# A change to a kernel

A Trainium2 kernel in Tile for eight cores. Each change is traced through the code before it is run; then its result is given, and at the end why.

## The inputs

From the reference program:

~~~python
D_MODEL = 1024
BATCH = 1
SEQ = 1024
DEPTH = 1
HEAD_DIM = 64
MIX_WIDTH = D_MODEL
A_HEADS = (MIX_WIDTH // 2) // HEAD_DIM
A_KV_HEADS = 2
A_GROUP = A_HEADS // A_KV_HEADS
B_HEADS = (MIX_WIDTH // 2) // HEAD_DIM
WINDOW = 128
BLOCK = 128
D_FF = 4 * D_MODEL
EPS = 1e-6
A_Q_W = A_HEADS * HEAD_DIM
A_KV_W = A_KV_HEADS * HEAD_DIM
B_W = B_HEADS * HEAD_DIM
IN_SPLITS = tuple(np.cumsum([A_Q_W, A_KV_W, A_KV_W, B_W, B_W, B_W]).tolist())
IN_WIDTH = A_Q_W + 2 * A_KV_W + 3 * B_W + B_HEADS
kernel_name = "hybrid_swa_sinks_fox_sqrelu"
_drawn_inputs = setup_float32
def setup_float32(seed: int = 0) -> dict:
    key = jax.random.key(0)
    ks = jax.random.split(key, 14)
    f32 = jnp.float32
    x = jax.random.normal(ks[0], (BATCH, SEQ, D_MODEL), f32)
    attn_norm_g = 1.0 + 0.02 * jax.random.normal(ks[1], (D_MODEL,), f32)
    w_in = jax.random.normal(ks[2], (D_MODEL, IN_WIDTH), f32) * D_MODEL ** -0.5
    b_forget = 2.0 + 0.5 * jax.random.normal(ks[3], (B_HEADS,), f32)
    q_norm_a = 1.0 + 0.02 * jax.random.normal(ks[4], (HEAD_DIM,), f32)
    k_norm_a = 1.0 + 0.02 * jax.random.normal(ks[5], (HEAD_DIM,), f32)
    sink_logits = 0.5 * jax.random.normal(ks[6], (A_HEADS,), f32)
    q_norm_b = 1.0 + 0.02 * jax.random.normal(ks[7], (HEAD_DIM,), f32)
    k_norm_b = 1.0 + 0.02 * jax.random.normal(ks[8], (HEAD_DIM,), f32)
    w_out = jax.random.normal(ks[9], (MIX_WIDTH, D_MODEL), f32) * MIX_WIDTH ** -0.5
    mlp_norm_g = 1.0 + 0.02 * jax.random.normal(ks[10], (D_MODEL,), f32)
    w_up = jax.random.normal(ks[11], (D_MODEL, D_FF), f32) * D_MODEL ** -0.5
    w_down = jax.random.normal(ks[12], (D_FF, D_MODEL), f32) * D_FF ** -0.5
    return {"x": x, "attn_norm_g": attn_norm_g, "w_in": w_in, "b_forget": b_forget,
            "q_norm_a": q_norm_a, "k_norm_a": k_norm_a, "sink_logits": sink_logits,
            "q_norm_b": q_norm_b, "k_norm_b": k_norm_b, "w_out": w_out,
            "mlp_norm_g": mlp_norm_g, "w_up": w_up, "w_down": w_down}
def setup_float32(seed=0):
    import zlib
    import numpy as np
    out = dict(_drawn_inputs(seed))
    spreads = {}
    factors = {'attn_norm_g': 4.898,
     'q_norm_a': 8.0,
     'k_norm_a': 8.0,
     'q_norm_b': 8.0,
     'k_norm_b': 8.0,
     'mlp_norm_g': 8.97,
     'sink_logits': 8.0}
    for name, (base, spread) in spreads.items():
        noise = np.random.default_rng([zlib.crc32(name.encode()), seed]).standard_normal(out[name].shape)
        drawn = base * np.exp(spread * noise) if base else spread * noise
        out[name] = __import__('jax').numpy.asarray(drawn.astype(out[name].dtype))
    for name, factor in factors.items():
        out[name] = (out[name] * factor).astype(out[name].dtype)
    return out
def setup_inputs():
    return {k: jnp.asarray(v).astype(jnp.bfloat16) for k, v in setup_float32(0).items()}
~~~

## The kernel

This version passes the check below.

~~~python
import ml_dtypes
import numpy as np
import concourse.bass as bass
import concourse.tile as tile
from concourse import mybir
from concourse.kernels.custom_comms.operand import DstId, get_peer_info, remote_transfer
from concourse.libnrt import PhysicalAddress, logical_to_physical_core_id
F32 = mybir.dt.float32
BF = mybir.dt.bfloat16
FP = mybir.dt.float16
ALU = mybir.AluOpType
ACT = mybir.ActivationFunctionType
AX = mybir.AxisListType
P = 128
NB = 8
GROUPS = [list(range(8))]
TG = [(0, 3), (3, 8)]
NEG = -1.0e30
EPS = 1e-6
MANUAL = {mybir.EngineType.PE, mybir.EngineType.Activation, mybir.EngineType.DVE, mybir.EngineType.Pool}
def input_shard_spec():
    return {}
def core_on_chip(arm, r):
    lg = arm.logical - arm.logical % 8 + r
    return PhysicalAddress.from_phys(logical_to_physical_core_id(lg, arm.node_id_4), node_id=arm.node_id_4)
def split_mask(mask):
    bits = [1 << b for b in range(16) if mask >> b & 1]
    n = len(bits) // 8
    return [sum(bits[g * n : (g + 1) * n]) for g in range(8)]
def tables():
    q = np.arange(P)[:, None]
    k = np.arange(P)[None, :]
    ident = np.eye(P, dtype=np.float32)
    causal = np.where(k <= q, 0.0, NEG).astype(np.float32)
    tri = (q <= k).astype(np.float32)
    ones = np.ones((P, P), np.float32)
    cst = np.concatenate([ident, causal, causal.T, tri, ones], 1)
    ab = np.zeros((8, P, 4 * P), np.float32)
    for h in range(8):
        s = 2.0 ** -(h + 1)
        diag = np.where(k <= q, -s * (q - k), NEG)
        prev = np.where(k > q, -s * (q + P - k), NEG)
        ab[h] = np.concatenate([prev, diag, prev.T, diag.T], 1)
    return cst.astype(ml_dtypes.bfloat16), ab.astype(ml_dtypes.bfloat16)
def kernel(tc, ins, outs):
    nc = tc.nc
    pid_s = nc.sync.partition_id()
    pid_g = nc.gpsimd.partition_id()
    pid_a = nc.scalar.partition_id()
    cst_np, ab_np = tables()
    cst_d = nc.inline_tensor(cst_np, name="cst_tab")
    ab_d = nc.inline_tensor(ab_np, name="ab_tab")
    x = ins["x"][0]
    w_in = ins["w_in"].rearrange("(c p) e -> p c e", p=P)
    w_out = ins["w_out"]
    w_up = ins["w_up"].rearrange("(c p) e -> p c e", p=P)
    w_down = ins["w_down"].rearrange("(c p) e -> p c e", p=P)
    out = outs[0][0]
    nc.scalar.preload_act_table_set("natural_log_exp_and_others")
    from contextlib import ExitStack
    with ExitStack() as st:
        cp = st.enter_context(tc.sbuf_pool(name="const", bufs=1))
        wp = st.enter_context(tc.sbuf_pool(name="wts", bufs=1))
        sp = st.enter_context(tc.sbuf_pool(name="work", bufs=2))
        ps = st.enter_context(tc.psum_pool(name="ps", bufs=1))
        xlo = wp.tile([P, 4, 1024], BF, name="xlo", tag="xlo")
        xhi = wp.tile([P, 4, 1024], BF, name="xhi", tag="wd1_2")
        xT = [(xlo if i < 4 else xhi)[:, i % 4, :].rearrange("p (c t) -> p c t", c=8) for i in range(NB)]
        sqs = [wp.tile([P, 4, 1024], BF, name=f"sqs{k}", tag=f"wd1_{k}") for k in range(2)]
        x0 = cp.tile([P, 1024], BF, name="x0")
        cst = cp.tile([P, 5 * P], BF, name="cst")
        wraw = wp.tile([P, 8, 512], BF, name="wraw", tag="wd1_3")
        g1r = cp.tile([8, P], BF, name="g1r")
        nc.sync.dma_start(out=x0[:], in_=x[0:P, :])
        nc.scalar.dma_start(out=cst[:, 0:P], in_=cst_d[:, 0:P])
        nc.scalar.dma_start(out=g1r[:], in_=ins["attn_norm_g"].rearrange("(c p) -> c p", p=P))
        wslot = wraw[:, :, 0:384].rearrange("p c (g u e) -> p c g u e", g=3, u=2)
        def wload(eng, pid, c0, g, u):
            col = (768 + 512 * g + pid * 64) if u == 0 else (pid * 64 if g == 0 else 384 + 128 * g + (pid // 4) * 64)
            cs = slice(c0, c0 + 4)
            eng.dma_start(out=wslot[:, cs, g, u, :], in_=w_in[:, cs, bass.ds(col, 64)])
        for c0, g in ((0, 0), (0, 1), (4, 0), (4, 1), (4, 2)):
            wload(nc.sync, pid_s, c0, g, 0)
        for c0, g in ((0, 0), (0, 1), (4, 0), (4, 1)):
            wload(nc.scalar, pid_a, c0, g, 1)
        wload(nc.gpsimd, pid_g, 0, 2, 0)
        wload(nc.gpsimd, pid_g, 0, 2, 1)
        nc.gpsimd.dma_start(out=wraw[:, :, 384:385], in_=w_in[:, :, bass.ds(2304 + pid_g, 1)])
        wload(nc.gpsimd, pid_g, 4, 2, 1)
        nc.sync.dma_start_transpose(out=xT[1], in_=x[P : 2 * P, :])
        sb = cp.tile([P, 2], BF, name="sb")
        for o, n in enumerate(("sink_logits", "b_forget")):
            nc.sync.dma_start(
                out=sb[:, o : o + 1],
                in_=ins[n][bass.ds(pid_s, 1)].rearrange("(o f) -> o f", o=1).broadcast_to([P, 1]),
            )
        gq = cp.tile([P, 4, 64], BF, name="gq")
        for o, n in enumerate(("q_norm_b", "q_norm_a", "k_norm_b", "k_norm_a")):
            nc.gpsimd.dma_start(
                out=gq[:, o, :], in_=ins[n].rearrange("(o f) -> o f", o=1).broadcast_to([P, 64])
            )
        nc.sync.dma_start_transpose(out=xT[2], in_=x[2 * P : 3 * P, :])
        nc.sync.dma_start(out=cst[:, P:], in_=cst_d[:, P:])
        abm = cp.tile([P, 4 * P], BF, name="abm")
        nc.sync.dma_start(out=abm[:], in_=ab_d[bass.ds(pid_s, 1), :, :].rearrange("o p f -> (o p) f"))
        g2r = cp.tile([8, P], BF, name="g2r")
        wo = wp.tile([P, 8, 1024], BF, name="wo")
        def load_wo(j):
            for z in range(2):
                nc.sync.dma_start(
                    out=wo[64 * z : 64 * z + 64, 2 * j : 2 * j + 2, :],
                    in_=w_out[z * 512 + j * 128 : z * 512 + (j + 1) * 128, :].rearrange("(r p) e -> p r e", p=64),
                )
        for i in range(3, NB):
            nc.sync.dma_start_transpose(out=xT[i], in_=x[i * P : (i + 1) * P, :])
            if i >= 4:
                load_wo(i - 4)
        nc.sync.dma_start(out=g2r[:], in_=ins["mlp_norm_g"].rearrange("(c p) -> c p", p=P))
        xown = cp.tile([P, 1024], BF, name="xown")
        nc.sync.dma_start(
            out=xown[:],
            in_=x.rearrange("(i r a) d -> r i a d", i=8, r=8)[bass.ds(pid_s, 1)].rearrange("o i a d -> (o i) a d"),
        )
        wu = [wp.tile([P, 8, 512], BF, name=f"wu{j}", tag=f"wu{j}") for j in range(8)]
        for j in range(8):
            n = 2 if j < 3 else 1
            for c in range(0, 8, n):
                nc.sync.dma_start(
                    out=wu[j][:, c : c + n, :], in_=w_up[:, c : c + n, j * 512 : (j + 1) * 512]
                )
        wd = [[wp.tile([P, 8, 512], BF, name=f"wd{h}_{j}", tag=f"wd{h}_{j}") for j in range(4)] for h in range(2)]
        def load_wd(h):
            for j in range(4):
                for c in range(8):
                    nc.sync.dma_start(
                        out=wd[h][j][:, c : c + 1, :],
                        in_=w_down[:, j * 8 + c : j * 8 + c + 1, h * 512 : (h + 1) * 512],
                    )
        load_wd(0)
        man = tc.manual_schedule(engines=MANUAL)
        st.enter_context(man)
        epsb = cp.tile([P, 1], F32, name="epsb")
        nc.vector.memset(epsb[:], EPS)
        onesb = cp.tile([P, 1], BF, name="onesb")
        nc.vector.memset(onesb[:], 1.0)
        qkT = cp.tile([P, 4, 1024], FP, name="qkT")
        vab = cp.tile([P, NB, 2, 65], BF, name="vab")
        nc.vector.memset(vab[:, :, :, 64:65], 1.0)
        tsrc = [cp.tile([P, 4, P], FP, name=f"tsrc{i}") for i in range(3)]
        maug = [cp.tile([P, 2, P], FP, name=f"maug{i}") for i in range(2)]
        es = [cp.tile([P, 2], F32, name=f"es{i}") for i in range(2)]
        for i in range(3):
            nc.vector.memset(tsrc[i][:], 0.0)
            nc.vector.memset(tsrc[i][:, 2:4, 64:65], 64.0)
            nc.vector.memset(tsrc[i][:, 0:1, 65:67], 64.0)
        for i in range(2):
            nc.vector.memset(maug[i][:], 0.0)
            nc.vector.memset(es[i][:], 0.0)
        spsum = cp.tile([P, 1], F32, name="spsum")
        nc.vector.memset(spsum[:], 0.0)
        idb = cst[:, 0:P]
        idf = cp.tile([P, P], FP, name="idf")
        nc.vector.tensor_copy(idf[:], idb)
        g1f = cp.tile([P, 8], F32, name="g1f")
        g1p = ps.tile([P, 8], BF, name="g1p", tag="tq")
        nc.tensor.transpose(g1p[:], g1r[:], idb[0:8, 0:8])
        nc.vector.tensor_copy(g1f[:], g1p[:])
        win = cp.tile([P, 8, 385], FP, name="win", tag="win")
        def scale_win(cs):
            for c in cs:
                if c % 4 < 3:
                    nc.vector.tensor_scalar(
                        out=win[:, c, :], in0=wraw[:, c, 0:385], scalar1=g1f[:, c : c + 1], scalar2=None, op0=ALU.mult
                    )
                else:
                    nc.scalar.activation(
                        out=win[:, c, :], in_=wraw[:, c, 0:385], func=ACT.Copy, scale=g1f[:, c : c + 1]
                    )
        recv = [cp.tile([16 * (b - a), 8, P], BF, name=f"recv{g}") for g, (a, b) in enumerate(TG)]
        S = {}
        R = {}
        def T0():
            tp = ps.tile([P, 8, P], BF, name="tp", tag="tp")
            for c in range(8):
                nc.tensor.transpose(tp[:, c, :], x0[:, c * P : (c + 1) * P], idb)
            warm = ps.tile([P, 4, P], BF, name="warm", tag="tq")
            for k in range(40):
                nc.tensor.transpose(warm[:, k % 4, :], idb, idb)
            nc.vector.tensor_copy(xT[0], tp[:])
        def Tsq(i):
            R["sqx", i] = sqx = sqs[i // 4][:, i % 4, :].rearrange("p (c t) -> p c t", c=8)
            (nc.vector if i < 6 else nc.gpsimd).tensor_tensor(out=sqx, in0=xT[i], in1=xT[i], op=ALU.mult)
        def J(i, lo=0, hi=8):
            if lo == 0:
                S[i] = dict(pj=ps.tile([P, 512], F32, name="pj", tag="tp" if i % 2 else "pj"))
            pj = S[i]["pj"]
            for c in range(lo, hi):
                nc.tensor.matmul(pj[:, 0:385], xT[i][:, c, :], win[:, c, :], start=(c == 0), stop=(c == 7))
            if hi == 8:
                sqx = R["sqx", i]
                for c in range(8):
                    nc.tensor.matmul(pj[:, 385:386], sqx[:, c, :], onesb[:], start=(c == 0), stop=(c == 7))
        def N1(i):
            b = S[i]
            b["pjs"] = pj = sp.tile([P, 386], F32, name="pjs")
            nc.scalar.copy(pj[:], b["pj"][:, 0:386])
        def N1b(i):
            b = S[i]
            pj = b["pjs"]
            b["r"] = r = sp.tile([P, 1], F32, name="r")
            nc.scalar.activation(out=r[:], in_=pj[:, 385:386], func=ACT.Ln, scale=1.0 / 1024, bias=epsb[:])
            yield
            b["sq"] = sq = sp.tile([P, 256], F32, name="sq")
            nc.scalar.activation(out=sq[:], in_=pj[:, 0:256], func=ACT.Square)
            yield
            nc.scalar.activation(out=r[:], in_=r[:], func=ACT.Exp, scale=-0.5)
            b["pg"] = pg = sp.tile([P, 256], F32, name="pg")
            nc.gpsimd.tensor_tensor(out=pg[:], in0=pj[:, 0:256], in1=gain[:], op=ALU.mult)
            if i < 4 or i == 7:
                VB(i)
            yield
        def VB(i):
            nc.gpsimd.tensor_scalar(
                out=vab[:, i, :, 0:64], in0=S[i]["pjs"][:, 256:384].rearrange("p (g d) -> p g d", g=2),
                scalar1=S[i]["r"][:], scalar2=None, op0=ALU.mult,
            )
        def A1(i):
            b = S[i]
            b["z"] = z = sp.tile([P, 1], F32, name="z")
            nc.scalar.activation(
                out=z[:], in_=b["pjs"][:, 384:385], func=ACT.Identity, scale=b["r"][:], bias=R["sbf"][:, 1:2]
            )
            yield
            b["a"] = a = sp.tile([P, 1], F32, name="a")
            nc.scalar.activation(out=a[:], in_=z[:], func=ACT.Abs)
            yield
            nc.scalar.activation(out=a[:], in_=a[:], func=ACT.Exp, scale=-1.0)
            yield
            nc.scalar.activation(out=a[:], in_=a[:], func=ACT.Ln, bias=1.0)
        def N2(i):
            b = S[i]
            pj = b["pjs"]
            b["v"] = v = sp.tile([P, 1], F32, name="v")
            nc.vector.tensor_scalar(
                out=v[:], in0=pj[:, 385:386], scalar1=64 * EPS / 1024, scalar2=64 * EPS * EPS,
                op0=ALU.mult, op1=ALU.add,
            )
            yield
            b["rs"] = rs = sp.tile([P, 4], F32, name="rs")
            nc.vector.tensor_reduce(
                out=rs[:], in_=b["sq"][:].rearrange("p (g d) -> p g d", g=4), axis=AX.X, op=ALU.add
            )
        def N3(i):
            b = S[i]
            rs = b["rs"]
            nc.scalar.activation(out=rs[:], in_=rs[:], func=ACT.Ln, bias=b["v"][:])
            nc.scalar.activation(out=rs[:], in_=rs[:], func=ACT.Exp, scale=-0.5)
        def TS(i):
            b = S[i]
            rs = b["rs"]
            nc.vector.tensor_tensor(
                out=tsrc[i % 3][:, :, 0:64],
                in0=b["pg"][:].rearrange("p (g d) -> p g d", g=4),
                in1=rs[:].unsqueeze(2).broadcast_to([P, 4, 64]),
                op=ALU.mult,
            )
        def N5(i):
            b = S[i]
            spl = sp.tile([P, 1], F32, name="spl")
            nc.vector.scalar_tensor_tensor(
                out=spl[:], in0=b["z"][:], scalar=0.0, in1=b["a"][:], op0=ALU.min, op1=ALU.subtract
            )
            yield
            hl = R["hl", i]
            nc.vector.tensor_copy(hl[:, 0:1], spl[:])
            yield
            nc.vector.tensor_tensor(out=hl[:, 1:2], in0=spl[:], in1=hl[:, 0:1], op=ALU.subtract)
            R["spl"] = spl
        def H(i):
            if i < NB - 1:
                spl = R["spl"]
                nc.gpsimd.tensor_tensor(out=spsum[:], in0=spsum[:], in1=spl[:], op=ALU.add)
                R["hl", i + 1] = h2 = sp.tile([P, 4], FP, name="hl", bufs=3)
                nc.gpsimd.tensor_copy(h2[:, 2:3], spsum[:])
                nc.gpsimd.tensor_tensor(out=h2[:, 3:4], in0=spsum[:], in1=h2[:, 2:3], op=ALU.subtract)
        def C(i, own=True):
            hl = R["hl", i]
            R["c1"] = c1 = S[i]["pj"][:, 400:401] if own else R["acc"][:, 130 + i % 2 : 131 + i % 2]
            nc.tensor.matmul(c1, tri, hl[:, 0:1], start=True, stop=False)
            nc.tensor.matmul(c1, tri, hl[:, 1:2], start=False, stop=(i == 0))
            if i > 0:
                nc.tensor.matmul(c1, ones, hl[:, 2:3], start=False, stop=False)
                nc.tensor.matmul(c1, ones, hl[:, 3:4], start=False, stop=True)
        def CE(i):
            c1 = R["c1"]
            ts = tsrc[i % 3]
            nc.vector.tensor_scalar(
                out=ts[:, 2, 65:66], in0=c1, scalar1=-1.0 / 64, scalar2=None, op0=ALU.mult
            )
            yield
            nc.vector.scalar_tensor_tensor(
                out=ts[:, 2, 66:67], in0=c1, scalar=-1.0 / 64, in1=ts[:, 2, 65:66], op0=ALU.mult, op1=ALU.subtract
            )
        def Q(i):
            ts = tsrc[i % 3]
            S[i]["tq"] = tq = ps.tile([P, 4, P], FP, name="tq", tag="tq")
            for s in range(4):
                nc.tensor.transpose(tq[:, s, :], ts[:, s, :], idf[:])
        def QE(i):
            nc.vector.tensor_copy(qkT[0:67, :, i * P : (i + 1) * P], S[i]["tq"][0:67, :, :])
        def chunks(i):
            lo = 0 if i > 0 else 1
            blks = [("A", s) for s in range(lo, 2)] + [("B", j) for j in range(i + 1)]
            return [blks[a : a + 4] for a in range(0, len(blks), 4)], lo
        def S1(i):
            t0 = slice(i * P, (i + 1) * P)
            chs, lo = chunks(i)
            S[i]["s1"] = []
            for ci, ch in enumerate(chs):
                s = ps.tile([P, 512], F32, name="s", tag="s", bufs=4)
                nA = sum(1 for t, _ in ch if t == "A")
                bl = [j for t, j in ch if t == "B"]
                if nA:
                    a0 = (i - 1 + lo) * P
                    nc.tensor.matmul(s[:, 0 : nA * P], idb, abm[:, lo * P : 2 * P], start=True, stop=False)
                    nc.tensor.matmul(
                        s[:, 0 : nA * P], qkT[0:67, 1, t0], qkT[0:67, 3, a0 : (i + 1) * P], start=False, stop=True
                    )
                if bl:
                    b0, b1 = bl[0], bl[-1]
                    has_d = b1 == i
                    nc.tensor.matmul(
                        s[:, nA * P : (nA + len(bl)) * P], qkT[0:67, 0, t0], qkT[0:67, 2, b0 * P : (b1 + 1) * P],
                        start=True, stop=not has_d,
                    )
                    if has_d:
                        e = nA + len(bl)
                        nc.tensor.matmul(
                            s[:, (e - 1) * P : e * P], idb, cmask[:, 0:P], start=False, stop=True
                        )
                S[i]["s1"].append((s, nA, len(bl)))
        def MAX(i):
            S[i]["mx"] = mx = sp.tile([P, 4], F32, name="mx")
            nb = 0
            for s, nA, nB in S[i]["s1"]:
                if nA == nB:
                    nc.vector.reduce_max(
                        mx[:, 0:2], s[:, 0 : (nA + nB) * P].rearrange("p (g f) -> p g f", g=2), axis=AX.X
                    )
                    nb += 1
                else:
                    if nA:
                        nc.vector.reduce_max(mx[:, 0:1], s[:, 0 : nA * P], axis=AX.X)
                    if nB:
                        nb += 1
                        nc.vector.reduce_max(mx[:, nb : nb + 1], s[:, nA * P : (nA + nB) * P], axis=AX.X)
                S[i]["nb"] = nb
                yield
        def MX(i):
            mx, nb = S[i]["mx"], S[i]["nb"]
            mg = maug[i % 2]
            if nb > 1:
                nc.vector.reduce_max(mx[:, 1:2], mx[:, 1 : nb + 1], axis=AX.X)
            yield
            nc.vector.tensor_scalar(
                out=mg[:, 1, 64:65], in0=mx[:, 0:1], scalar1=R["sbf"][:, 0:1], scalar2=-1.0 / 64, op0=ALU.max, op1=ALU.mult
            )
            yield
            nc.vector.tensor_scalar(
                out=mg[:, 0, 64:65], in0=mx[:, 1:2], scalar1=-1.0 / 64, scalar2=None, op0=ALU.mult
            )
        def ES(i):
            nc.scalar.activation(
                out=es[i % 2][:, 0:1], in_=maug[i % 2][:, 1, 64:65], func=ACT.Exp, scale=64.0, bias=R["sbf"][:, 0:1]
            )
        def M(i, tag="s", bufs=4):
            tm = ps.tile([P, 2, P], FP, name="tm", tag=tag, bufs=bufs)
            for s in range(2):
                nc.tensor.transpose(tm[:, s, :], maug[i % 2][:, s, :], idf[:])
            nc.scalar.copy(qkT[64:65, 0:2, i * P : (i + 1) * P], tm[64:65, :, :])
        def S2(i):
            t0 = slice(i * P, (i + 1) * P)
            chs, lo = chunks(i)
            S[i]["p"] = {}
            S[i]["s2"] = []
            for ci, ch in enumerate(chs):
                if i == 5 and ci == 1:
                    s = ps.tile([P, 4, P], F32, name="s2", tag="acc")
                else:
                    s = ps.tile([P, 4, P], F32, name="s2", tag="s", bufs=4)
                for b, (t, j) in enumerate(ch):
                    if t == "A":
                        kb = i - 1 + j
                        nc.tensor.matmul(
                            s[:, b, :], idb, abm[:, (2 + j) * P : (3 + j) * P], start=True, stop=False
                        )
                        nc.tensor.matmul(
                            s[:, b, :], qkT[0:67, 3, kb * P : (kb + 1) * P], qkT[0:67, 1, t0], start=False, stop=True
                        )
                    else:
                        nc.tensor.matmul(
                            s[:, b, :], qkT[0:67, 2, j * P : (j + 1) * P], qkT[0:67, 0, t0], start=True, stop=(j < i)
                        )
                        if j == i:
                            nc.tensor.matmul(s[:, b, :], idb, cmask[:, P : 2 * P], start=False, stop=True)
                S[i]["s2"].append((s, ch))
        def EXs(i):
            for ci in range(len(S[i]["s2"])):
                EX(i, ci)
                yield
        def EX(i, ci):
            s, ch = S[i]["s2"][ci]
            p = sp.tile([P, 4, P], BF, name="p", bufs=5)
            nc.scalar.activation(out=p[:, 0 : len(ch), :], in_=s[:, 0 : len(ch), :], func=ACT.Exp)
            for b, tj in enumerate(ch):
                S[i]["p"][tj] = p[:, b, :]
        def PV(i):
            lo = 0 if i > 0 else 1
            pt = S[i]["p"]
            S[i]["acc"] = acc = R["acc"][:, 0:130].rearrange("p (g d) -> p g d", g=2)
            for s in range(lo, 2):
                nc.tensor.matmul(acc[:, 0, :], pt["A", s], vab[:, i - 1 + s, 1, :], start=(s == lo), stop=(s == 1))
            for j in range(i + 1):
                nc.tensor.matmul(acc[:, 1, :], pt["B", j], vab[:, j, 0, :], start=(j == 0), stop=(j == i))
        def PN(i):
            acc = S[i]["acc"]
            den = sp.tile([P, 2], F32, name="den")
            nc.vector.tensor_tensor(out=den[:], in0=acc[:, :, 64], in1=es[i % 2][:], op=ALU.add)
            yield
            nc.vector.reciprocal(den[:], den[:])
            yield
            mix = sp.tile([P, 2, 64], BF, name="mix", bufs=8)
            nc.vector.tensor_tensor(
                out=mix[:], in0=acc[:, :, 0:64], in1=den[:].unsqueeze(2).broadcast_to([P, 2, 64]), op=ALU.mult
            )
            S[i] = dict(mix=mix)
        def OPT(g):
            n = 16 * (TG[g][1] - TG[g][0])
            rT = ps.tile([P, 8, n], BF, name="rT", tag="tq")
            for r in range(8):
                nc.tensor.transpose(rT[:, r, :], recv[g][:, r, :], idb[0:n, 0:n])
            mT = sp.tile([P, 8, n], BF, name=f"mT{g}", tag="mT")
            yield
            if g == 0:
                nc.scalar.copy(mT[:], rT[:])
            else:
                nc.vector.tensor_copy(mT[:], rT[:])
            R["mT", g] = mT
            yield
        def OP(g, z, parts, tag, bufs=1, evac=True, mid=False):
            mT = R["mT", g]
            hs = slice(TG[g][0] * 16, TG[g][1] * 16)
            nt = hs.stop - hs.start
            n = 8 // parts
            po = ps.tile([P, n, nt], F32, name="po", tag=tag, bufs=bufs)
            cs = slice(z * n, z * n + n)
            for c in range(n):
                w = slice((z * n + c) * P, (z * n + c + 1) * P)
                nc.tensor.matmul(po[:, c, :], xown[:, w], idb[:, hs], start=True, stop=False)
                for r in range(8):
                    nc.tensor.matmul(po[:, c, :], wo[:, r, w], mT[:, r, :], start=False, stop=(r == 7))
                if mid and 2 * c + 2 == n:
                    yield
            if not evac:
                yield
            nc.vector.tensor_tensor(
                out=R["hT"][:, cs, hs], in0=po[:], in1=R["g2f"][:, cs].unsqueeze(2).broadcast_to([P, n, nt]),
                op=ALU.mult,
            )
            yield
            nc.scalar.copy(R["x1T"][:, cs, hs], po[:])
            nc.scalar.activation(out=R["sqT"][:, cs, hs], in_=po[:], func=ACT.Square)
        def U(g, j, tag, pool=False, bufs=1):
            hs = slice(TG[g][0] * 16, TG[g][1] * 16)
            nt = hs.stop - hs.start
            pu = ps.tile([P, 4, nt], F32, name="pu", tag=tag, bufs=bufs)
            for f in range(4):
                for c in range(8):
                    nc.tensor.matmul(
                        pu[:, f, :], wu[j][:, c, f * P : (f + 1) * P], R["hT"][:, c, hs],
                        start=(c == 0), stop=(c == 7),
                    )
                if f < 3:
                    yield
            rl = sp.tile([P, 4, nt], F32, name="rl", tag="rl", bufs=2)
            nc.scalar.activation(out=rl[:], in_=pu[:], func=ACT.Relu)
            hd = R["hid"][:, j, :, hs]
            if pool:
                nc.gpsimd.tensor_tensor(out=hd, in0=rl[:], in1=rl[:], op=ALU.mult)
            else:
                nc.vector.scalar_tensor_tensor(
                    out=hd, in0=pu[:], scalar=0.0, in1=rl[:], op0=ALU.max, op1=ALU.mult
                )
            yield
        def X1a(h):
            if h == 0:
                R["xt"] = ps.tile([P, 8, P], BF, name="xt", tag="tq")
                R["ssp"] = ps.tile([P, 512], F32, name="ssp", tag="acc")
            for c in range(4 * h, 4 * h + 4):
                nc.tensor.transpose(R["xt"][:, c, :], R["x1T"][:, c, :], idb)
            for c in range(4 * h, 4 * h + 4):
                nc.tensor.matmul(R["ssp"][:, 0:1], R["sqT"][:, c, :], onesb[:], start=(c == 0), stop=(c == 7))
        def X1():
            R["tail"] = tail = wp.tile([P, 8, 1024], BF, name="tail", tag="wo")
            nc.vector.tensor_copy(tail[:, 0, :], R["xt"][:].rearrange("p c d -> p (c d)"))
            r2 = sp.tile([P, 1], F32, name="r2")
            nc.vector.tensor_scalar(
                out=r2[:], in0=R["ssp"][:, 0:1], scalar1=1.0 / 1024, scalar2=EPS, op0=ALU.mult, op1=ALU.add
            )
            nc.vector.reciprocal(r2[:], r2[:])
            R["r2"] = r2
        def send(i):
            mix = S[i]["mix"]
            g = next(k for k, (a, b) in enumerate(TG) if a <= i < b)
            a, b = TG[g]
            cc = R["cc"]
            incs[g] += cc.remote_dma_broadcast_einops(
                recv[g][16 * (i - a) : 16 * (i - a) + 16, :, :],
                mix[:].rearrange("p g d -> p (g d)"),
                remote_sem=cc.sems[g],
                rearrange="R (S a) f -> S a R f",
            )
        def arrive(g):
            cc = R["cc"]
            cc.wait_inc(cc.sems[g], incs[g], acquire=[recv[g][:]])
        def weave(*gens):
            gens = [g for g in gens if g is not None]
            while gens:
                gens = [g for g in gens if next(g, gens) is None]
        utags = ["tp", "acc", "tp", "tq", "tp", "s", "acc", "pj"]
        def U0(j):
            tag = utags[j] if j < 8 else ("tp", "pj")[j % 2]
            return U(j // 8, j % 8, tag, pool=j < 3, bufs=4 if tag == "s" else 1)
        if True:
            with ExitStack() as est:
                incs = [0, 0]
                T0()
                Tsq(0)
                scale_win(range(8))
                cmask = cst[:, P : 3 * P]
                tro = cp.tile([P, 2 * P], FP, name="tro")
                tri = tro[:, 0:P]
                ones = tro[:, P : 2 * P]
                R["sbf"] = sbf = cp.tile([P, 2], F32, name="sbf")
                g2f = cp.tile([P, 8], F32, name="g2f")
                gain = cp.tile([P, 256], F32, name="gain")
                nc.gpsimd.memset(gain[:, 128:256], 1.0)
                nc.gpsimd.tensor_tensor(
                    out=gain[:, 0:128].rearrange("p (g d) -> p g d", g=2),
                    in0=gq[:, 0:2, :], in1=gq[:, 2:4, :], op=ALU.mult,
                )
                nc.gpsimd.tensor_scalar(
                    out=gain[:, 0:128], in0=gain[:, 0:128], scalar1=8.0, scalar2=None, op0=ALU.mult
                )
                def banks(tag="acc"):
                    R["acc"] = ps.tile([P, 512], F32, name="acc", tag=tag)
                def quarters():
                    for j in range(16):
                        yield from U0(j)
                fq = quarters()
                def fill(n):
                    for _ in range(n):
                        next(fq)
                R["hl", 0] = sp.tile([P, 4], FP, name="hl", bufs=3)
                ok = lambda i: 0 <= i < NB
                banks()
                J(0)
                Tsq(1)
                nc.vector.tensor_copy(sbf[:], sb[:])
                nc.vector.tensor_copy(tro[:], cst[:, 3 * P : 5 * P])
                N1(0)
                weave(N1b(0))
                J(1)
                a0 = A1(0)
                next(a0)
                N1(1)
                weave(a0, N1b(1))
                weave(N2(0))
                Tsq(2)
                J(2)
                N3(0)
                weave(N5(0))
                H(0)
                TS(0)
                C(0, False)
                weave(CE(0))
                weave(A1(1))
                weave(N2(1))
                J(3, 0, 4)
                Tsq(3)
                Q(0)
                QE(0)
                N1(2)
                N3(1)
                weave(N5(1))
                H(1)
                TS(1)
                C(1, False)
                weave(CE(1))
                weave(N1b(2))
                S1(0)
                weave(MAX(0))
                Tsq(4)
                weave(A1(2))
                weave(MX(0), N2(2))
                Tsq(5)
                for s in range(3, NB):
                    if s == 4:
                        cc = R["cc"] = est.enter_context(
                            tc.collective(replica_groups=GROUPS, shared_outs=[r[:] for r in recv], sems=2)
                        )
                    if ok(s - 2):
                        Q(s - 2)
                        QE(s - 2)
                    if 3 <= s < 5:
                        Tsq(s + 3)
                    N3(s - 1)
                    pn = 4 < s < 8
                    weave(N5(s - 1), PN(s - 5) if pn else None)
                    if pn:
                        send(s - 5)
                    H(s - 1)
                    if s > 4:
                        VB(s - 1)
                    if ok(s - 3):
                        ES(s - 3)
                    if ok(s - 1):
                        TS(s - 1)
                    banks()
                    J(s, 4 if s == 3 else 0)
                    if ok(s - 3):
                        M(s - 3)
                    if ok(s - 1):
                        C(s - 1, s > 3)
                        weave(CE(s - 1))
                    N1(s)
                    weave(N1b(s))
                    if ok(s - 2):
                        S1(s - 2)
                        mx = MAX(s - 2)
                        if s == 7:
                            Q(6)
                            next(mx)
                            QE(6)
                        weave(mx)
                    if ok(s - 3):
                        S2(s - 3)
                    weave(A1(s), EXs(s - 3) if ok(s - 3) else None)
                    weave(MX(s - 2) if ok(s - 2) else None, N2(s))
                    if s == 4:
                        g2p = ps.tile([P, 8], BF, name="g2p", tag="s", bufs=4)
                        nc.tensor.transpose(g2p[:], g2r[:], idb[0:8, 0:8])
                        nc.vector.tensor_copy(g2f[:], g2p[:])
                    if ok(s - 4):
                        PV(s - 4)
                load_wd(1)
                mid = cp.tile([P, 3, 1024], BF, name="mid", tag="win")
                R["hT"] = mid[:, 0, :].rearrange("p (c t) -> p c t", c=8)
                R["x1T"] = mid[:, 1, :].rearrange("p (c t) -> p c t", c=8)
                R["sqT"] = mid[:, 2, :].rearrange("p (c t) -> p c t", c=8)
                R["hid"] = wp.tile([P, 8, 4, P], BF, name="hid", tag="xlo")
                R["g2f"] = g2f
                S1(6)
                arrive(0)
                op0 = OPT(0)
                next(op0)
                N3(7)
                M(5, "tp", 1)
                banks("pj")
                PV(4)
                weave(N5(7), PN(3))
                send(3)
                ES(5)
                next(op0)
                TS(7)
                C(7, False)
                weave(CE(7))
                m6 = MAX(6)
                next(m6)
                S2(5)
                weave(EXs(5))
                Q(7)
                QE(7)
                next(m6)
                oa = OP(0, 0, 2, "tp", evac=False)
                next(oa)
                weave(m6)
                S1(7)
                weave(MX(6))
                next(oa)
                ob = OP(0, 1, 2, "s", 4, evac=False, mid=True)
                next(ob)
                M(6, "tq", 1)
                next(ob)
                m7 = MAX(7)
                next(m7)
                banks("acc")
                PV(5)
                next(m7)
                S2(6)
                next(m7)
                next(ob)
                weave(PN(4), MX(7))
                send(4)
                weave(oa, EXs(6))
                ES(6)
                fill(4)
                weave(PN(5))
                send(5)
                M(7, "tq", 1)
                ES(7)
                banks("pj")
                PV(6)
                fill(2)
                S2(7)
                weave(EXs(7))
                weave(PN(6))
                send(6)
                fill(6)
                banks("pj")
                PV(7)
                weave(PN(7))
                send(7)
                arrive(1)
                weave(ob)
                fill(14)
                weave(OPT(1))
                fill(4)
                weave(OP(1, 0, 2, "s", 4))
                weave(OP(1, 1, 2, "s", 4))
                fill(2)
                X1a(0)
                for j in range(8):
                    fill(4)
                    if j == 1:
                        X1a(1)
                        X1()
            tail = R["tail"]
            every = [wp.tile([P, 2, 8, 256], BF, name=f"every{h}", tag=f"wu{h}") for h in range(2)]
            for e in every:
                nc.gpsimd.memset(e[:], 0.0)
            with tc.collective(replica_groups=GROUPS, shared_outs=[e[:] for e in every], sems=4) as c2:
                for q in range(4):
                    yq = tail[:, 1, q * 256 : (q + 1) * 256]
                    parts = [(0, 256)] if q < 3 else [(0, 128), (128, 256)]
                    for a, b in parts:
                        pd = ps.tile([P, 512], F32, name="pd", tag="s", bufs=4)
                        for fb in range(32):
                            nc.tensor.matmul(
                                pd[:, a:b],
                                R["hid"][:, fb // 4, fb % 4, :],
                                wd[q // 2][fb // 8][:, fb % 8, (q % 2) * 256 + a : (q % 2) * 256 + b],
                                start=(fb == 0), stop=(fb == 31),
                            )
                        nc.vector.scalar_tensor_tensor(
                            out=yq[:, a:b], in0=pd[:, a:b], scalar=R["r2"][:],
                            in1=tail[:, 0, q * 256 + a : q * 256 + b], op0=ALU.mult, op1=ALU.add,
                        )
                    ev = every[q // 2][:, q % 2]
                    for arm in tc.SwitchCoreId([mybir.EngineType.Pool]):
                        rank = arm.logical % 8
                        base = core_on_chip(arm, 0)
                        peer = get_peer_info(arm.pa, base)
                        masks = split_mask(peer.peer_dma_mask)
                        c2.remote_dma_fused([
                            remote_transfer(
                                dst_ids=[DstId(rid=peer.peer_routing_id, pnc=peer.peer_pid)],
                                dma_engine_mask=masks[i],
                                remote_sem=c2.sems[q].sem,
                                src=yq[16 * i : 16 * i + 16, :],
                                dst=ev[16 * rank : 16 * rank + 16, i, :],
                            )
                            for i in range(8)
                        ])
                        if rank == 0:
                            n = 0
                            for r in range(8):
                                n += bin(get_peer_info(core_on_chip(arm, r), base).peer_dma_mask).count("1")
                            c2.wait_inc(c2.sems[q], n, acquire=[ev])
        ov = out.rearrange("(i p) d -> p i d", i=8)
        for q in range(4):
            nc.sync.dma_start(out=ov[:, :, q * 256 : (q + 1) * 256], in_=every[q // 2][:, q % 2])
~~~

## The check

Each version is built for the chip and then run in the instruction-level simulator with its race detector on. The run must end, and the outputs must be finite and agree with the reference within bounds. A version can fail by a data race, a semaphore race, a deadlock, NaN or inf, wrong values, a read of memory that it has not written, or a refusal by the build. The simulator fills memory that was never written with NaN and refuses most reads of bytes that still belong to an earlier tile. Tile gives a tile its slot at its first write; tiles of one tag take their slots in the order in which the code first writes them, while other ready work may be reordered; a deadlock over slots is found when the kernel is built. The race detector takes semaphore waits and drains, with what follows from them, as order. Queue order serves between TensorE's matmuls and transposes, except in the row-tile case below; on another engine it does not order a compute instruction's write after an earlier compute instruction's read, whatever the distance. It also counts as data races, when nothing orders them, two engines on one PSUM bank and 32-partition quadrant, reads included; two matmuls from different row tiles of one tiling mode into one bank and quadrant; and two Pool instructions in which different Q7 cores both read or both write the same 16 partitions, the cores being counted from each operand's start partition. A wait on an engine's compute instruction covers its earlier compute instructions. Most reads of SBUF or PSUM bytes last written under another tensor's name are refused, padding included.

## Change 1, to the kernel above

~~~diff
--- before.py
+++ after.py
@@ -189,7 +189,7 @@
             nc.vector.tensor_copy(xT[0], tp[:])
         def Tsq(i):
             R["sqx", i] = sqx = sqs[i // 4][:, i % 4, :].rearrange("p (c t) -> p c t", c=8)
-            (nc.vector if i < 6 else nc.gpsimd).tensor_tensor(out=sqx, in0=xT[i], in1=xT[i], op=ALU.mult)
+            (nc.vector if i < 5 else nc.gpsimd).tensor_tensor(out=sqx, in0=xT[i], in1=xT[i], op=ALU.mult)
         def J(i, lo=0, hi=8):
             if lo == 0:
                 S[i] = dict(pj=ps.tile([P, 512], F32, name="pj", tag="tp" if i % 2 else "pj"))
@@ -563,6 +563,7 @@
                         next(fq)
                 R["hl", 0] = sp.tile([P, 4], FP, name="hl", bufs=3)
                 ok = lambda i: 0 <= i < NB
+                ahead = {3: 4, 4: 6, 5: 4, 6: 2, 7: 0, 8: 0}
                 banks()
                 J(0)
                 Tsq(1)
@@ -577,6 +578,7 @@
                 weave(a0, N1b(1))
                 weave(N2(0))
                 Tsq(2)
+                Tsq(3)
                 J(2)
                 N3(0)
                 weave(N5(0))
@@ -586,8 +588,8 @@
                 weave(CE(0))
                 weave(A1(1))
                 weave(N2(1))
-                J(3, 0, 4)
-                Tsq(3)
+                J(3, 0, ahead[3])
+                Tsq(4)
                 Q(0)
                 QE(0)
                 N1(2)
@@ -600,7 +602,6 @@
                 weave(N1b(2))
                 S1(0)
                 weave(MAX(0))
-                Tsq(4)
                 weave(A1(2))
                 weave(MX(0), N2(2))
                 Tsq(5)
@@ -612,8 +613,8 @@
                     if ok(s - 2):
                         Q(s - 2)
                         QE(s - 2)
-                    if 3 <= s < 5:
-                        Tsq(s + 3)
+                    if 3 < s < 6:
+                        Tsq(s + 2)
                     N3(s - 1)
                     pn = 4 < s < 8
                     weave(N5(s - 1), PN(s - 5) if pn else None)
@@ -627,9 +628,11 @@
                     if ok(s - 1):
                         TS(s - 1)
                     banks()
-                    J(s, 4 if s == 3 else 0)
+                    J(s, ahead[s])
                     if ok(s - 3):
                         M(s - 3)
+                    if s == 3:
+                        J(s + 1, 0, ahead[s + 1])
                     if ok(s - 1):
                         C(s - 1, s > 3)
                         weave(CE(s - 1))
@@ -637,6 +640,8 @@
                     weave(N1b(s))
                     if ok(s - 2):
                         S1(s - 2)
+                        if s > 3 and ahead[s + 1]:
+                            J(s + 1, 0, ahead[s + 1])
                         mx = MAX(s - 2)
                         if s == 7:
                             Q(6)
~~~

### Trace

1. The diff in order.
 - `Tsq`: the engine test becomes `i < 5`, so `Tsq(5)` moves from DVE to Pool. It reads `xT[5]` (in `xhi`) and writes `sqs[1][:, 1]`.
 - A new dict `ahead = {3: 4, 4: 6, 5: 4, 6: 2, 7: 0, 8: 0}` is added.
 - `Tsq(3)` moves before `J(2)`.
 - `J(3, 0, 4)` becomes `J(3, 0, ahead[3])`, and `Tsq(4)` takes the place of the old `Tsq(3)`.
 - The old `Tsq(4)` after `MAX(0)` goes.
 - The loop's `Tsq(s+3)` for s=3,4 becomes `Tsq(s+2)` for s=4,5.
 - `J(s, ...)` starts at `ahead[s]`; at s=3 `J(4, 0, 6)` is added after `M(0)`.
 - For s>3 `J(s+1, 0, ahead[s+1])` is added after `S1(s-2)` when the count is nonzero. PSUM tags `pj` and `tp` are touched.

2. Coverage of the contraction. Every tile needs c=0..7 exactly once, `start` at 0, `stop` at 7.
 - i=3: `J(3,0,4)` then, at s=3, `J(3,4)`.
 - i=4: `J(4,0,6)` at s=3, `J(4,6)` at s=4.
 - i=5: `J(5,0,4)` at s=4, `J(5,4)` at s=5.
 - i=6: `J(6,0,2)` at s=5, `J(6,2)` at s=6.
 - i=7: at s=6 `ahead[7]` is 0, so the guard skips it; at s=7 `J(7,0)` runs all eight.
 - At s=7 `ahead[8]` is 0, a key that exists, so no J(8) and no KeyError.

 `if lo == 0` allocates `S[i]` once for each i, since every second part has lo>0. The counts are complete.

3. Is `R["sqx", i]` set before the part with hi==8 reads it? `Tsq(3)` precedes `J(2)`; `Tsq(4)` precedes `Q(0)`; `Tsq(5)` stands after `MX(0)`; `Tsq(6)` is at s=4 and `Tsq(7)` at s=5. The consumers are `J(3,4)` at s=3, `J(4,6)` at s=4, `J(5,4)` at s=5, `J(6,2)` at s=6 and `J(7,0)` at s=7. The early parts have hi<8 and never enter `if hi == 8`. Each of i=0..7 is computed once, none twice: the loop's s=3 trip now does none, s=4 gives 6, s=5 gives 7. Every square is written ahead of its matmul.

4. The bank under J(4). Tag `pj` has one slot, and `J(4,0,6)` at s=3 writes a new tile there while the previous owner is `S[2]["pj"]`. Does anything later use that owner? `N1(2)` reads it, and it stands before the loop. `C(s - 1, s > 3)` at s=3 is `C(2, False)`, and it comes after the new J(4). With `own` False it takes `R["acc"][:, 130 ...]`, column 130+0, in the acc bank, so the old tile is not touched. Had it been `own`, the order would have been fatal; the `s > 3` argument prevents that.

5. The bank under J(5). At s=4 `C(3, True)` writes `S[3]["pj"][:, 400:401]`, tag `tp`, and `CE(3)` reads it twice on DVE. `J(5,0,4)` comes after both, after `N1b(4)` and `S1(2)`. The slot is released by `N1(3)` (s=3) and `CE(3)`, both earlier in the written order. Likewise at s=5 `C(4, True)`/`CE(4)` finish with `pj` before `J(6,0,2)` is written. At s=6 `C(5)`/`CE(5)` finish with `tp`, and `J(7)` takes it at s=7. At s=7 `C(6)` uses `S[6]["pj"]` in `pj`, which nobody retakes until `banks("pj")` after the loop.

6. Can the slot waits close a cycle under the manual order? PE at `J(5,0,4)` waits on DVE `CE(3)`; that waits on PE `C(3)`, earlier on PE, and on DVE work written earlier. `J(6,0,2)` waits on `CE(4)` in the same pattern; `J(4,0,6)` waits on ACT `N1(2)`, which waits on `J(2)`. Each release hangs only on instructions written before the new first write, so the written order satisfies all of them. No cycle forms.

7. Open accumulation groups. The Trainium skill's PSUM page says a second `first_mm` in the same bank and quadrant clears the first group's bits and the next matmul overwrites. Is another start issued in the bank while a J group is half done?
 - J(4) open in `pj`, from s=3 to s=4: `C(2)` goes to acc, `S1(1)` and `S2(0)` to `s`, `Q(2)` to `tq`, the next `M(1)` comes after `J(4,6)`, and `g2p` is not until s=4's end. None is in `pj`.
 - J(5) open in `tp`, s=4 to s=5: `S2(1)` and `g2p` in `s`, `PV(0)` in acc, `Q(3)` in `tq`. None in `tp`.
 - J(6) open in `pj`, s=5 to s=6: `S2(2)` in `s`, `PV(1)` in acc, `Q(4)` in `tq`.

 The column-385 group and column-400 group start only after their J has stopped, and `N1` has its copy ordered before `C` by the dependence on the tile. Sums survive.

8. PSUM collisions. While J(5) is in `tp`, do ACT or DVE read that bank? Readers at that time work on acc, `s`, `tq` and `pj` (`N1(4)` reads `pj`). `tp`'s earlier readers are waited for through the slot release. At s=5, `CE(4)` reads `pj`, and `J(6)` waits for it. This closes too.

9. `Tsq(5)` on Pool. Both operands and the output are bf16 SBUF, 128 partitions from partition 0, so GpSimd is legal and each Q7 core keeps its own 16. The output slice belongs to `sqs[1]`, whose slot is taken by `Tsq(4)` on DVE, at index 0; index 1 is disjoint. `xT[5]` is written by a transposing DMA under the `xhi` name, a tracked dependence.

10. Earlier DVE waits on DMA: `Tsq(3)` and `Tsq(4)` now stall DVE until transposes 3 and 4 land. Do those DMAs depend on DVE? They write `xlo` and `xhi`, and the sync loads before them wait on no compute. `wd1_1` is still first written by a Tsq, ahead of `load_wd(1)`. `J(4,0,6)` reads `xT[4]`, chunks 0..5, after the same transpose; `win` is scaled by `scale_win(range(8))` well before. The stall costs time only.

11. `Tsq(6)` and `Tsq(7)` now follow the collective's opening at s=4. They are Pool instructions reading local tiles; `send(0)` at s=5 comes after `Tsq(7)`. `xlo`, `wd1_*` and `win` are reused only after the loop, past every J and Tsq. No buffer shifts owner early.

12. Weighing. Nothing certain or possible has been found. The riskiest new access is `J(4,0,6)` taking `pj` before `C(2)` is written; it is closed by `C(s - 1, s > 3)`, which sends that matmul to `R["acc"]`. For J(5) and J(6) the placement after `CE(s-1)` closes it. The forecast is that the version passes.

Verdict before the run: it passes the check (chance of passing: 95 in 100).

### Result

The version passed the check.

## Why change 1 passed

A near version deadlocked:

~~~text
concourse.bass_interp.DeadlockException: Deadlock detected!
Tile pj_668 (needed by I-669, InstMatmult from kernel.py::198) is waiting for a slot of tag 'tp' of pool 'ps' (bufs=1); all of that tag's slots are held by pj_488.
Tile wd1_1_233 (needed by I-1052, InstDMACopy from kernel.py::135) is waiting for a slot of tag 'wd1_1' (without tag= or offset=, a tile's tag is its name) of pool 'wts' (bufs=1); all of that tag's slots are held by sqs1_116.
Tile wd1_2_234 (needed by I-1060, InstDMACopy from kernel.py::135) is waiting for a slot of tag 'wd1_2' (without tag= or offset=, a tile's tag is its name) of pool 'wts' (bufs=1); all of that tag's slots are held by xhi_114.
[cut]
~~~

From that version to this one:

~~~diff
--- before.py
+++ after.py
@@ -632,5 +632,5 @@
                     if ok(s - 3):
                         M(s - 3)
-                    if ahead[s + 1]:
+                    if s == 3:
                         J(s + 1, 0, ahead[s + 1])
                     if ok(s - 1):
@@ -641,4 +641,6 @@
                     if ok(s - 2):
                         S1(s - 2)
+                        if s > 3 and ahead[s + 1]:
+                            J(s + 1, 0, ahead[s + 1])
                         mx = MAX(s - 2)
                         if s == 7:
~~~

The easiest break is a one-slot PSUM tag taken by the early part of the next projection while the old tile still has a use to come. `J(5)` needs tag `tp`, held by `J(3)`'s tile. At s=4 `C(s - 1, s > 3)` still writes column 400 of that tile and `CE(3)` reads it. Here `if s > 3 and ahead[s + 1]:` puts `J(5, 0, 4)` after both, so its slot wait is for work written earlier. `J(6, 0, 2)` likewise follows `CE(4)` on tag `pj`.

The near version ran `if ahead[s + 1]:` straight after `M(s - 3)`, before `C(3, True)`. The manually ordered PE then waits at `J(5)` for a slot that only its own later `C(3)`, and `CE(3)` on DVE after it, can free. The message matches: a `pj` tile waits for 'tp', held by `pj_488`, likely `J(3)`'s tile. The `wd1_1` and `wd1_2` lines likely follow, since stalled `J` parts still read `sqs1` and `xhi`.

At s=3 the early place is safe because `C(2, False)` writes `R["acc"]`, and `N1(2)`, the old `pj` tile's last reader, stands earlier. The rule, a slot is taken at first write and freed only after the holder's last use, comes from the code and the message.

On a chip. No chip run of this version is shown, and a pass in the simulator leaves that open.

The trace in hindsight. The forecast was right. Step 5 decided it, by placing `J(5, 0, 4)` and `J(6, 0, 2)` after `CE(3)` and `CE(4)`; step 6 turned that into the absence of a cycle, and step 4 closed the s=3 case through `C(2, False)`. The recount agrees: chunks 4+4, 6+2, 4+4, 2+6 and 0+8 for tiles 3 to 7, squares 6 and 7 at s=4 and s=5. The result settles the doubts on slots, open groups and the move of `Tsq(5)` to Pool as far as the check goes. No step rested on left-out lines.

To carry over. When a projection is started early in a one-slot PSUM tag under a manual schedule, check for each trip that every later-written use of the current holder, here the column-400 write in `C` and its read in `CE`, comes before the new tile's first write.
